# A change to a kernel

A Trainium2 kernel in raw Bass. Each change is traced through the code before it is run; then its result is given, and at the end why.

## The inputs

From the reference program:

~~~python
D_MODEL = 1024
BATCH = 1
SEQ = 1024
DEPTH = 1
DEC_BATCH = 8
DEC_SEQ = 4
PAST_LEN = 8192
PAGE_SIZE = 128
HEAD_DIM = 64
D_A = D_MODEL // 2
N_HEADS_A = D_A // HEAD_DIM
DILATED_PATTERNS = ((128, 1), (512, 4), (2048, 16))
MAX_WINDOW = max(w for w, _ in DILATED_PATTERNS)
BAND_BLOCK = 128
POOL_WINDOWS = (2, 4, 8, 16)
N_POOL_GROUPS = len(POOL_WINDOWS)
D_B = D_MODEL // 4
POOL_GROUP_DIM = D_B // N_POOL_GROUPS
POOL_BUF = max(POOL_WINDOWS) - 1
D_C = D_MODEL // 4
N_HEADS_C = D_C // HEAD_DIM
N_MEM = 256
D_MIX = D_A + D_B + D_C
D_IN = 3 * D_A + D_B + D_C
SPLITS = (D_A, 2 * D_A, 3 * D_A, 3 * D_A + D_B)
N_EXPERT_GROUPS = 4
EXPERTS_PER_GROUP = 8
TOP_K_INNER = 2
D_EXPERT = D_MODEL // 4
DN_ALPHA = (2.0 * DEPTH) ** 0.25
DN_BETA = (8.0 * DEPTH) ** -0.25
LN_EPS = 1e-5
ATTN_SCALE = HEAD_DIM ** -0.5
kernel_name = "hymba_dilated_pool_hmoe_step"
~~~

The reference program's inputs, by name, type and shape:

~~~text
x_prompt: float32 [1, 1024, 1024]
x_sample: float32 [8, 4, 1024]
cache_win_k: float32 [1, 8, 2048, 8, 64]
cache_win_v: float32 [1, 8, 2048, 8, 64]
state_pool: float32 [1, 8, 15, 256]
cache_mem_k: float32 [1, 8, 256, 4, 64]
cache_mem_v: float32 [1, 8, 256, 4, 64]
mem_prompt: float32 [1, 256, 1024]
w_in: float32 [1, 1024, 2048]
w_mem_kv: float32 [1, 1024, 512]
w_pool: float32 [1, 4, 64, 64]
pool_scale: float32 [1, 256]
w_o: float32 [1, 1024, 1024]
ln1_g: float32 [1, 1024]
ln1_b: float32 [1, 1024]
ln2_g: float32 [1, 1024]
ln2_b: float32 [1, 1024]
w_r1: float32 [1, 1024, 4]
b_r1: float32 [1, 4]
w_r2: float32 [1, 4, 1024, 8]
b_r2: float32 [1, 4, 8]
w_gate: float32 [1, 4, 8, 1024, 256]
w_up: float32 [1, 4, 8, 1024, 256]
w_down: float32 [1, 4, 8, 256, 1024]
~~~

## The kernel

This version passes the check below. Parts that the changes do not touch are left out, as marked.

~~~python
from contextlib import ExitStack
import concourse.bass as bass
import numpy as np
from concourse import mybir
F32 = mybir.dt.float32
F32R = mybir.dt.float32r
U32 = mybir.dt.uint32
ALU = mybir.AluOpType
ACT = mybir.ActivationFunctionType
AX = mybir.AxisListType
P = 128
D = 1024
KT = D // P
# ... lines 14 to 17 left out
CH = SEQ // P + 1
# ... lines 19 to 21 left out
N_MEM = 256
# ... lines 23 to 49 left out
def shape_constants():
# ... lines 51 to 72 left out
    small = np.concatenate([np.eye(P), tri, np.ones((P, P)), iota, inv.reshape(P, 34),
# ... lines 74 to 76 left out
    return {"c_table": table.astype(f), "c_sample": sample.astype(f), "c_small": small.astype(f)}
class Steps:
    def __init__(self, eng, sem):
        self.eng, self.sem, self.n = eng, sem, 0
# ... lines 81 to 84 left out
def build(nc, I, O):
    ctx = ExitStack()
    with ctx:
        def sem(name):
            return ctx.enter_context(nc.semaphore(name))
        def overlay(name, off, a, b):
            with ExitStack() as place:
                if off:
                    place.enter_context(nc.sbuf_tensor(name + "_before", [P, off], F32))
# ... lines 94 to 107 left out
        PS = ctx.enter_context(nc.psum_tensor("psum", [P, 8 * 512], F32))
        CS = ctx.enter_context(nc.sbuf_tensor("consts", [P, 4 * P + 34 + 2 * CH], F32))
        ST = ctx.enter_context(nc.sbuf_tensor("stats", [P, 420], F32))
        h1_d = nc.dram_tensor("h1_d", [TOK, D], F32, kind="Internal").ap()
        pair_d = nc.dram_tensor("pair_d", [NPAIR, D], F32, kind="Internal").ap()
        def at(off, *dims):
# ... lines 114 to 117 left out
            elif len(dims) == 3:
                v = v.rearrange("p (a b c) -> p a b c", a=dims[0], b=dims[1])
            elif len(dims) == 4:
                v = v.rearrange("p (a b c d) -> p a b c d", a=dims[0], b=dims[1], c=dims[2])
            return v
        def bank(n):
            return PS[:, 512 * n:512 * n + 512]
        ident, tri, ones, iota = (CS[:, P * n:P * n + P] for n in range(4))
        pool_inv = CS[:, 4 * P:4 * P + 34].rearrange("p (a b) -> p a b", a=2)
        tok1 = CS[:, 4 * P + 34:4 * P + 34 + CH]
        valid = CS[:, 4 * P + 34 + CH:4 * P + 34 + 2 * CH]
        QT, KTT, QC, UH = at(0, 4, TOK), at(4224, 4, TOK), at(8448, 2, TOK), 16
        V = at(10560, CH, D_A)
        KM, VM = at(15168, 2, N_MEM), at(15680, 2, D_C)
# ... lines 132 to 138 left out
        MT = at(39568, KT, N_MEM)
# ... lines 140 to 146 left out
        PMS, PTM = at(49296, N_MEM), at(49552, 2, P)
# ... lines 148 to 169 left out
        MN, DEN, RD = ST[:, 0:96], ST[:, 96:192], ST[:, 192:288]
# ... lines 171 to 187 left out
        s_w = [sem(f"s_w{g}") for g in range(5)]
        s_mem, s_state = sem("s_mem"), sem("s_state")
        s_proj, s_hi, s_lo = sem("s_proj"), sem("s_hi"), sem("s_lo")
        s_pe_d, s_pe_a = sem("s_pe_d"), sem("s_pe_a")
        s_copy = [sem(f"s_copy{i}") for i in range(2)]
        s_store = sem("s_store")
        s_pool = sem("s_pool")
        s_tb = [sem(f"s_tb{i}") for i in range(2)]
        s_ring = [sem(f"s_ring{i}") for i in range(2)]
        s_S, s_min, s_exp = sem("s_S"), sem("s_min"), sem("s_exp")
# ... lines 198 to 204 stand in the diff
        s_std, s_h1 = sem("s_std"), sem("s_h1")
        s_ht, s_hte, s_rt = sem("s_ht"), sem("s_hte"), sem("s_rt")
        s_h1d = sem("s_h1d")
        s_M, s_rank, s_oh, s_ohx, s_idx = sem("s_M"), sem("s_rank"), sem("s_oh"), sem("s_ohx"), sem("s_idx")
        s_rx, s_ra = sem("s_rx"), sem("s_ra")
        s_pair, s_flag, s_gv, s_gs = (sem(n) for n in ("s_pair", "s_flag", "s_gv", "s_gs"))
        s_gf = [[sem(f"s_gf{i}_{h}") for h in range(2)] for i in range(4)]
        s_wd = [sem(f"s_wd{i}") for i in range(5)]
        s_gx = [sem(f"s_gx{i}") for i in range(5)]
        s_past = sem("s_past")
# ... lines 215 to 231 left out
        def row_sum(c):
# ... lines 233 to 235 left out
            return PS[:, 1024 * (j % 4):1024 * (j % 4) + 1024]
# ... lines 237 to 249 left out
        def parts(high, low, *ix):
            return tuple(t[(slice(None),) + ix] for t in (high, low))
# ... lines 252 to 269 left out
        for m in range(2):
            proj.append((KM[:, m, :], lambda k, m=m: WF[0][:, k, m * P:m * P + P], lambda k: MT[:, k, :], W_G["m"], 1.0, P, N_MEM))
        for m in range(2):
            proj.append((VM[:, m, :], lambda k, m=m: MT[:, k, m * P:m * P + P], lambda k: WF[0][:, k, 256:512], W_G["m"], 1.0, P, N_MEM))
        NPROJ = len(proj)
        last_of = {g: max(n for n, t in enumerate(proj) if t[3] == g) for g in range(5)}
        def proj_out(n, copy):
            d, _, _, _, _, m, w = proj[n]
            src = bank(n % 8)[0:m, 0:w]
            if isinstance(d, tuple):
                copy(d[0], src[:, 0:w - SMP])
                return copy(d[1], src[:, w - SMP:w].rearrange("p (b t) -> p b t", t=DT))
            return copy(d, src)
# ... lines 283 to 286 left out
        splits = []
        for k in range(KT):
            splits += [(s_xk[k], 32, XF[:, k, :], XH[:, k, :], XL[:, k, :]),
                       (s_xk[k], 32, WF[0][:, k, :], WH[0][:, k, :], WL[0][:, k, :])]
        for g in (1, 2, 3):
            sl = W_SLOT[g]
            splits += [(s_w[g], 16) + tuple(t[sl][:, k:k + 2, :] for t in (WF, WH, WL)) for k in range(0, KT, 2)]
        splits_of = {0: range(0, 2 * KT), 1: range(2 * KT, 2 * KT + 4), 2: range(2 * KT + 4, 2 * KT + 8), 3: range(2 * KT + 8, 2 * KT + 12)}
        def rounded_part(act, j):
            load, count, full, high, _ = splits[j]
            act.wait_ge(load, count)
            nc.scalar.copy(high, full).then_inc(s_hi, 1)
        def rest(dve, j):
            _, _, full, high, low = splits[j]
            dve.wait_ge(s_hi, j + 1)
            nc.vector.tensor_tensor(low, full, high.bitcast(F32), ALU.subtract).then_inc(s_lo, 1)
        def splits_after(n):
            for g in (2, 3):
                q = n // 2 - (last_of[g - 2] // 2 + 1)
                if 0 <= q < 4:
                    return [splits_of[g][q]]
            return []
        def wo_parts(k):
            return WO[:, k, :], WOH[:, k, :], WOL[:, k, :]
        def cat_parts(c):
# ... lines 312 to 320 stand in the diff
            nb = i + 1 if kind == "w" else 2
            unit_items.append(list(range(len(items), len(items) + (nb + 1) // 2)))
            items += [(u, list(range(b0, min(b0 + 2, nb))), nb) for b0 in range(0, nb, 2)]
        NI = len(items)
        on_act = [units[u][0] == "w" or n % 2 == 1 for n, (u, _, _) in enumerate(items)]
        copied = [sum(on_act[m] == on_act[n] for m in range(n + 1)) for n in range(NI)]
        def item_done(eng, n):
            if on_act[n]:
                eng.wait_ge(s_Ta, copied[n])
            else:
                eng.wait_ge(s_Td, copied[n])
        extra = {u: [] for u in range(-1, NU)}
# ... lines 333 to 342 left out
        xlist = [e for u in range(-1, NU) for e in extra[u]]
        xnum = {e: n for n, e in enumerate(xlist)}
        xbank = {e: 6 + (u + 1) % 2 for u in range(-1, NU) for e in extra[u]}
        x_before = [sum(len(extra[w]) for w in range(-1, u)) for u in range(NU)]
        ring_user = [e for e in xlist if e[0] in ("ss", "pv", "ms", "mpv")]
        ring_no = {e: n for n, e in enumerate(ring_user)}
        def ring_dmas(e):
            return sum(4 if t < 3 else 1 for t in pv_tiles(e[2])) if e[0] == "pv" else 1
        def pv_tiles(p):
            return range(2 * p, min(2 * p + 2, NVT))
        def ring_ready(eng, e):
# ... lines 354 to 360 stand in the diff
            elif hp == 0:
                proj_done(sp, n_x - 1)
            for s in range(2):
                sp.dma_start(TB[hp % 2][s], I["c_table"][2 * hp + s]).then_inc(s_tb[hp % 2], 16)
        def ring_load(n, e):
            off = RING[n % 2]
            if e[0] == "ss":
                return [at(off, 4, 4 * KC)], [I["winkT"][e[1]].rearrange("p a n -> p a n")]
            if e[0] == "pv":
                dst = at(off, 2, 4, 512)
# ... lines 371 to 382 left out
            if e[0] == "ms":
                return [at(off, 2, DB * N_MEM)], [I["memkT"]]
# ... lines 385 to 404 left out
        def transposed_out(eng, copy, n):
# ... lines 406 to 408 left out
            return copy(PTB[n % 4].rearrange("p a b -> p (a b)")[:, 0:w], bank(4 + n % 2)[:, 0:w])
# ... lines 410 to 415 left out
        def _(sp):
            xv = I["xT"].rearrange("(k p) n -> p k n", p=P)
            wv = I["w_in"]
            for k in range(KT):
                sp.dma_start(XF[:, k, :], xv[:, k, :]).then_inc(s_xk[k], 16)
                sp.dma_start(WF[0][:, k, :], wv[0][:, k, :]).then_inc(s_xk[k], 16)
                if k == 1:
                    sp.dma_start(CS[:, :], I["c_small"]).then_inc(s_const, 16)
# ... lines 424 to 471 left out
            sp.dma_start(WO[:, 0:4, :], wo[:, 0:4, :]).then_inc(s_wo[0], 16)
            sp.wait_ge(s_xp, xnum[("mpv",)] + 1)
            sp.dma_start(WO[:, 4:8, :], wo[:, 4:8, :]).then_inc(s_wo[1], 16)
            item_done(sp, NI - 1)
            item_done(sp, NI - 2)
            sp.wait_ge(s_OB, NU)
# ... lines 478 to 485 left out
            for c in range(CH):
# ... lines 487 to 500 left out
                if c == 6:
                    sp.wait_ge(s_lo, len(splits) + CH)
# ... lines 503 to 555 left out
        def _(pe):
            def mm(out, lhsT, rhs, start, stop):
                return nc.tensor.matmul(out, lhsT, rhs, start=start, stop=stop, skip_group_check=True)
            def product(n, k):
                _, lt, rh, g, _, m, w = proj[n]
                out, l, r = bank(n % 8)[0:m, 0:w], lt(k), rh(k)
                if g == 4:
                    return mm(out, l, r, k == 0, k == KT - 1)
                mm(out, l[0], r[0], k == 0, False)
                mm(out, l[0], r[1], False, False)
                return mm(out, l[1], r[0], False, k == KT - 1)
# ... lines 567 to 576 left out
                if g == 4:
                    pe.wait_ge(s_w[4], 16)
                    pe.wait_ge(s_mem, 16)
                proj_done(pe, n - 8)
                for k in range(KT):
                    last = product(n, k)
                last.then_inc(s_proj, 1)
            proj_done(pe, NPROJ - 1)
            pe.wait_ge(s_const, 16)
            def scores(u):
# ... lines 587 to 594 stand in the diff
                    for s in range(2):
                        h = slice(64 * s, 64 * s + 64)
                        q = (QT if kind == "w" else QC)[h, hp, i * P:i * P + P]
                        k = (KTT if kind == "w" else KM)[h, hp, a:a + w]
                        o = score_at(u, s) + a
                        last = mm(PS[:, o:o + w], q, k, True, True)
                        if a + w == width:
                            last.then_inc(s_S, 1)
            def transposes(n):
                u, blocks, _ = items[n]
# ... lines 605 to 609 left out
                for j, kb in enumerate(blocks):
                    for s in range(2):
                        last = nc.tensor.transpose(b[:, (2 * j + s) * P:(2 * j + s) * P + P], SP[(u % 3) * 2 + s][:, kb * P:kb * P + P], ident)
                last.then_inc(s_T, 1)
            def values(n):
                u, blocks, nb = items[n]
                kind, hp, i = units[u]
# ... lines 617 to 622 left out
                for j, kb in enumerate(blocks):
                    for s in range(2):
                        c = (2 * hp + s) * HD
                        v = (V if kind == "w" else VM)[:, kb, c:c + HD]
                        last = mm(b[64 * s:64 * s + 64, 0:P], v, PTB[n % 4][:, 2 * j + s, :], kb == 0, kb == nb - 1)
                last.then_inc(s_PV, 1)
            def x_step(e, u):
# ... lines 630 to 635 left out
                if e[0] == "knew":
                    for m in range(4):
                        last = nc.tensor.transpose(bx[0:SMP, m * P:m * P + P], KTT[:, m, SEQ:TOK], ident)
                elif e[0] == "pool":
                    pe.wait_ge(s_pool, e[1] // 2 + 1)
                    if e[1] < 4:
                        t, hf = e[1] // 2, e[1] % 2
                        for g in range(2):
                            r = slice(64 * g, 64 * g + 64)
                            last = mm(bx[r, 0:512], WPL2[r, t, :], PA[r, t, UH + 512 * hf:UH + 512 * hf + 512], True, True)
                    else:
                        for t in range(2):
                            for g in range(2):
                                r = slice(64 * g, 64 * g + 64)
                                last = mm(bx[r, t * SMP:t * SMP + SMP], WPL2[r, t, :], SA[r, t, :, PB:PB + DT], True, True)
                elif e[0] == "ss":
                    g, kc = e[1] // 4, e[1] % 4
                    ring_ready(pe, e)
                    if e[1] == 0:
                        pe.wait_ge(s_qb, 1)
                    kt = at(RING[ring_no[e] % 2], 4, 4, KC)
                    for hp in range(4):
                        for b in range(4):
                            last = mm(bx[32 * b:32 * b + 32, 0:KC], QBD[:, g, hp, b, :], kt[:, hp, b, :], hp == 0, hp == 3)
                    if kc == 3:
                        for hp in range(4):
                            for b in range(4):
                                last = mm(bx[32 * b:32 * b + 32, KC:KC + SMP], QBD[:, g, hp, b, :], KTT[:, hp, SEQ:TOK], hp == 0, hp == 3)
                elif e[0] == "st":
                    _, g, hf = e
                    pe.wait_ge(s_srd, 1 + g)
                    for j in range(4):
                        t = 4 * hf + j
                        m = P if t < NVT else SMP
                        last = nc.tensor.transpose(bx[0:m, j * P:j * P + P], SS[:, g, t * P:t * P + m], ident)
                elif e[0] == "pv":
                    _, g, p = e
                    ring_ready(pe, e)
                    vt = at(RING[ring_no[e] % 2], 2, 4, 512)
                    for t in pv_tiles(p):
                        for b in range(4):
                            last = mm(bx[32 * b:32 * b + 32, :], PTS[:, g, t, 32 * b:32 * b + 32], vt[:, t % 2, b, :],
                                      t == 2 * p, p < 3 and t == 2 * p + 1)
                    if p == 3:
                        for b in range(4):
                            last = mm(bx[32 * b:32 * b + 32, :], PTS[0:SMP, g, NVT, 32 * b:32 * b + 32], V[0:SMP, CH - 1, :], False, True)
                elif e[0] in ("ot", "mo"):
                    for hp in range(4):
                        last = nc.tensor.transpose(bx[:, hp * P:hp * P + P], OA[:, hp * P:hp * P + P], ident)
                elif e[0] == "ms":
                    ring_ready(pe, e)
                    km = at(RING[ring_no[e] % 2], 2, DB, N_MEM)
                    for j in range(4):
                        for n in range(4):
                            hp, b = n // 2, 2 * j + n % 2
                            last = mm(bx[32 * j:32 * j + 32, 0:N_MEM], QBM[:, hp, b, :], km[:, hp, b, :], n == 0, n == 3)
                elif e[0] == "mt":
                    pe.wait_ge(s_srd, 3)
                    for t in range(2):
                        last = nc.tensor.transpose(bx[:, t * P:t * P + P], PMS[:, t * P:t * P + P], ident)
                else:
                    ring_ready(pe, e)
                    vm = at(RING[ring_no[e] % 2], DB, 2, D_C)
                    for o in range(2):
                        for t in range(2):
                            for j in range(4):
                                last = mm(bx[32 * j:32 * j + 32, D_C * o:D_C * o + D_C], PTM[:, t, 32 * j:32 * j + 32],
                                          vm[:, 2 * j + o, t, :], t == 0, t == 1)
                last.then_inc(s_xp, 1)
            for e in extra[-1]:
                x_step(e, -1)
# ... lines 707 to 714 stand in the diff
                        values(n - 1)
                for e in extra[u]:
                    x_step(e, u)
            values(NI - 1)
            pe.wait_ge(s_OB, NU)
            def mix(c, n, ks):
                if n == 0 and c >= 2 and ks[0] == 0:
                    pe.wait_ge(s_r, c - 1)
                m = rows(c)
                pe.wait_ge(s_lo, len(splits) + c + 1)
                o = PS[0:m, 1024 * (c % 2) + 512 * n:1024 * (c % 2) + 512 * n + 512]
                for k in ks:
# ... lines 727 to 733 stand in the diff
                if n and ks[-1] == KT - 1:
                    last.then_inc(s_mix, 1)
            def h1_transposes(c):
                pe.wait_ge(s_h1, c + 1)
                m = rows(c)
                for hf in range(2):
                    if c >= 1:
                        pe.wait_ge(s_hte, 2 * (c - 1) + hf + 1)
                    for j in range(4):
                        k = 4 * hf + j
                        last = nc.tensor.transpose(bank(4 + hf)[:, j * P:j * P + m], H1[0:m, c, k * P:k * P + P], ident[0:m, 0:m])
                    last.then_inc(s_ht, 1)
            def router(c):
# ... lines 747 to 749 left out
                elif c < CH - 1:
                    pe.wait_ge(s_M, c)
                pe.wait_ge(s_hte, 2 * c + 2)
                for k in range(KT):
                    last = mm(logits(c), H1T[:, k, 0:m], WRT[:, k, :], k == 0, k == KT - 1)
                last.then_inc(s_rt, 1)
            def rank(c):
# ... lines 757 to 761 left out
                mm(o, tri[0:m, 0:m], RM[c % 2][0:m, :], True, False)
                mm(o, ones[:, 0:m], RMP[c % 3], False, True).then_inc(s_rank, 1)
            def positions(c):
                m = rows(c)
                pe.wait_ge(s_oh, 2 * c + 1)
                mm(bank(2)[:, 0:NE], OH[2 * c][0:m, :], RVT[0][0:m, c, :], c == 0, c == CH - 1)
                pe.wait_ge(s_oh, 2 * c + 2)
                mm(bank(2)[:, 0:2 * NE].rearrange("p (a e) -> p a e", a=2), OH[2 * c + 1][0:m, :],
                   RVT[1][0:m, c, :].unsqueeze(1).broadcast_to([m, 2, NE]), False, c == CH - 1).then_inc(s_ohx, 1)
            def gates(c):
                m = rows(c)
                for k in range(2):
# ... lines 774 to 782 stand in the diff
                if c >= 2:
                    rank(c - 2)
                mix(c, 0, second)
                if c:
                    h1_transposes(c - 1)
                mix(c, 1, first)
                if c:
                    router(c - 1)
                mix(c, 1, second)
            rank(CH - 2)
# ... lines 793 to 798 stand in the diff
            pe.wait_ge(s_gv, 1)
            for c in range(CH - 1):
                gates(c)
            rank(CH - 1)
            positions(CH - 1)
# ... lines 804 to 813 stand in the diff
                    pe.wait_ge(s_xl, 2 * e)
                for hf in range(2):
                    for j in range(4):
                        k = 4 * hf + j
                        last = nc.tensor.transpose(bank(hf)[:, j * P:j * P + CAP], XG[e % 5][0:CAP, k * P:k * P + P], ident[0:CAP, 0:CAP])
                    last.then_inc(s_tp, 1)
            def gate_up(e):
                pe.wait_ge(s_xl, 2 * e + 2)
                if e >= 2:
                    pe.wait_ge(s_av, e - 1)
                o = bank(2 + e % 2)[0:CAP, :]
                xh, xl, wh, wl = XGH[e % 2], XGL[e % 2], GUH[e % 2], GUL[e % 4]
                for k in range(KT):
                    if k % 2 == 0:
                        pe.wait_ge(s_wl, 4 * e + k // 2 + 1)
                    mm(o, xh[:, k, :], wh[:, k, :], k == 0, False)
                    mm(o, xh[:, k, :], wl[:, k, :], False, False)
                    last = mm(o, xl[:, k, :], wh[:, k, :], False, k == KT - 1)
                    if k % 4 == 3:
                        last.then_inc(s_gu, 1)
            def active_transposes(e):
# ... lines 835 to 837 left out
                for f in range(2):
                    last = nc.tensor.transpose(bank(6)[:, f * P:f * P + CAP], ACTV[e % 2][0:CAP, f * P:f * P + P], ident[0:CAP, 0:CAP])
                last.then_inc(s_tt, 1)
            def down(e):
                pe.wait_ge(s_at, e + 1)
                pe.wait_ge(s_wd[e % 5], 16 * (e // 5 + 1))
                for n in range(2):
                    if e:
                        pe.wait_ge(s_yd, 2 * (e - 1) + n + 1)
                    for f in range(2):
                        last = mm(bank(4 + n)[0:CAP, :], AT[e % 2][:, f, 0:CAP], WD[e % 5][:, f, 512 * n:512 * n + 512], f == 0, f == 1)
# ... lines 849 to 858 left out
            with overflow(pe):
                pe.wait_ge(s_yd, 2 * NE)
                with pe.Fori(0, BLOCKS) as b:
                    for n in range(2 * CH):
                        pe.wait_ge(o_oh, b * 2 * CH + (n + 1))
                        mm(bank(1)[:, 0:4], OOH[n % 4], OVAL[:, n % 2, n // 2, :], n == 0, n == 2 * CH - 1).then_inc(o_ohx, 1)
                    pe.wait_ge(o_g, b * 16 + 16)
                    for hf in range(2):
                        for j in range(4):
                            k = 4 * hf + j
                            last = nc.tensor.transpose(bank(hf)[:, j * P:j * P + P], XG[0][:, k * P:k * P + P], ident)
                        last.then_inc(o_tp, 1)
                    pe.wait_ge(o_w, b * 32 + 32)
                    pe.wait_ge(o_xgt, b * 2 + 2)
                    for n in range(4):
                        for k in range(KT):
                            last = mm(bank(2)[:, n * P:n * P + P], GUF[0][:, k, n * P:n * P + P], OXGT[:, k, :], k == 0, k == KT - 1)
                    last.then_inc(o_gu, 1)
                    pe.wait_ge(o_at, b + 1)
                    for n in range(2):
                        for f in range(2):
                            last = mm(bank(4 + n), AT[0][:, f, :], WD[0][:, f, 512 * n:512 * n + 512], f == 0, f == 1)
                    last.then_inc(o_y, 1)
# ... lines 882 to 887 stand in the diff
                if j >= 4:
                    pe.wait_ge(s_f1, PE_SUM[j - 4] + 1)
                for n in range(2):
                    o = row_sum(c)[0:m, 512 * n:512 * n + 512]
                    mm(o, ident[0:m, 0:m], YP[c][0:m, 0, 512 * n:512 * n + 512], True, False)
                    last = mm(o, ident[0:m, 0:m], YP[c][0:m, 1, 512 * n:512 * n + 512], False, True)
                last.then_inc(s_ysum, 1)
        @block.scalar
        def _(act):
            for j in range(splits_of[1][-1] + 1):
                rounded_part(act, j)
            for n in range(1, NPROJ, 2):
                act.wait_ge(s_proj, n + 1)
                proj_out(n, lambda to, src: nc.scalar.activation(to, src, ACT.Copy, scale=proj[n][4])).then_inc(s_pe_a, 1)
                for j in splits_after(n):
                    rounded_part(act, j)
            def evac(n):
                if on_act[n]:
                    act.wait_ge(s_T, n + 1)
                    transposed_out(act, nc.scalar.copy, n).then_inc(s_Ta, 1)
            def exps(u, s):
                kind, hp, i = units[u]
                w = P * (i + 1) if kind == "w" else N_MEM
                x = 2 * u + s
                act.wait_ge(s_min, x + 1 if kind == "w" else 2 * u + 2)
                sp = SP[(u % 3) * 2 + s]
                if kind == "c":
                    act.wait_ge(s_T, unit_items[u - 3][-1] + 1)
                src = sp[:, 0:w] if kind == "w" else PS[:, score_at(u, s):score_at(u, s) + w]
                nc.scalar.activation(sp[:, 0:w], src, ACT.Exp, scale=-1.0, bias=MN[:, x:x + 1],
                                     accum_out=DEN[:, x:x + 1]).then_inc(s_exp, 1)
            def x_act(e):
                if e in (("ss", 3), ("ss", 7)):
                    g = e[1] // 4
                    act.wait_ge(s_smin, g + 1)
                    nc.scalar.activation(SS[:, g, 0:NK + SMP], SS[:, g, 0:NK + SMP], ACT.Exp, scale=-1.0,
                                         bias=SMN[:, g:g + 1], accum_out=SDEN[:, g:g + 1]).then_inc(s_sexp, 1)
                if e == ("ms",):
                    act.wait_ge(s_smin, 3)
                    nc.scalar.activation(PMS, bank(xbank[e])[:, 0:N_MEM], ACT.Exp, scale=-1.0,
                                         bias=SMN[:, 2:3], accum_out=SDEN[:, 2:3]).then_inc(s_sexp, 1)
            def o_out(u):
                kind, hp, i = units[u]
                act.wait_ge(s_PV, unit_items[u][-1] + 1)
# ... lines 932 to 967 stand in the diff
                for hf in range(2):
                    act.wait_ge(s_ht, 2 * c + hf + 1)
                    if c >= 1:
                        act.wait_ge(s_rt, c)
                    nc.scalar.copy(H1T[:, 4 * hf:4 * hf + 4, 0:m],
                                   bank(4 + hf).rearrange("p (j n) -> p j n", j=4)[:, :, 0:m]).then_inc(s_hte, 1)
            def exponents(c0, c1):
                c = slice(c0, c1)
                turn = 2 if c1 == CH else 0
                act.wait_ge(s_rx, turn + 1)
# ... lines 978 to 980 left out
            def weights_rounded(e):
                if e >= 2:
                    act.wait_ge(s_gu, 2 * (e - 1))
                for q in range(4):
# ... lines 985 to 987 left out
                    nc.scalar.copy(GUH[e % 2][:, k, :], GUF[e % 4][:, k, :]).then_inc(s_wh, 1)
            for c in range(CH):
# ... lines 990 to 992 left out
                if c == CH - 1:
                    act.wait_ge(s_lo, len(splits) + CH)
# ... lines 995 to 1000 left out
                if c + 4 < CH:
                    cat_rounded(c + 4)
            nc.scalar.activation(MV2[:, 2, 3:4], EPSC, ACT.Exp).then_inc(s_root, 1)
            h1t_copy(CH - 1)
            def tokens_rounded(e):
                for hf in range(2):
# ... lines 1007 to 1009 left out
                    nc.scalar.copy(XGH[e % 2][:, 4 * hf:4 * hf + 4, :],
# ... lines 1011 to 1016 left out
            def active_out(e):
# ... lines 1018 to 1020 left out
                nc.scalar.copy(AT[e % 2][:, :, 0:CAP], bank(6)[:, 0:2 * P].rearrange("p (a n) -> p a n", a=2)[:, :, 0:CAP]).then_inc(s_at, 1)
# ... lines 1022 to 1033 left out
            with overflow(act):
                with act.Fori(0, BLOCKS) as b:
                    for hf in range(2):
                        act.wait_ge(o_tp, b * 2 + (hf + 1))
                        nc.scalar.copy(OXGT[:, 4 * hf:4 * hf + 4, :], bank(hf).rearrange("p (j n) -> p j n", j=4)).then_inc(o_xgt, 1)
# ... lines 1039 to 1055 left out
        def _(dve):
            step = Steps(dve, s_dve)
# ... lines 1058 to 1068 left out
            def mins(u, s):
                kind, hp, i = units[u]
                x = 2 * u + s
                ps = PS[:, score_at(u, s):]
                if kind == "w":
                    dve.wait_ge(s_S, x + 1)
                    if i == 0:
                        dve.wait_ge(s_tb[hp % 2], 32 * (hp // 2 + 1))
                    if u >= 3 and s == 0:
                        dve.wait_ge(s_T, unit_items[u - 3][-1] + 1)
                    w = P * (i + 1)
                    V_.tensor_tensor_reduce(SP[(u % 3) * 2 + s][:, 0:w], ps[:, 0:w], TB[hp % 2][s][:, SEQ - w:SEQ],
# ... lines 1081 to 1087 stand in the diff
                    dve.wait_ge(s_T, n + 1)
                    transposed_out(dve, V_.tensor_copy, n).then_inc(s_Td, 1)
            def divided(u, s):
                kind, hp, i = units[u]
                w = P * (i + 1) if kind == "w" else N_MEM
                x = 2 * u + s
                if kind == "c" and s == 0:
                    return
                first = x if kind == "w" else x - 1
                dve.wait_ge(s_exp, x + 1)
                V_.reciprocal(RD[:, first:x + 1], DEN[:, first:x + 1]).then_inc(s_rd, x + 1 - first)
                dve.wait_ge(s_rd, x + 1)
                for y in range(first, x + 1):
                    p = SP[(u % 3) * 2 + y % 2][:, 0:w]
                    V_.tensor_scalar(p, p, RD[:, y:y + 1], None, ALU.mult).then_inc(s_norm, 1)
# ... lines 1103 to 1114 left out
            def x_out(e):
# ... lines 1116 to 1120 left out
                elif e[0] == "pool":
# ... lines 1122 to 1127 left out
                elif e[0] == "ss":
# ... lines 1129 to 1135 left out
                    else:
# ... lines 1137 to 1139 left out
                        V_.tensor_reduce(SMN[:, g:g + 1], SS[:, g, 0:NK + SMP], AX.X, ALU.min).then_inc(s_smin, 1)
                        pending.append((g, NK + SMP, SS[:, g, :]))
                elif e[0] == "st":
                    _, g, hf = e
# ... lines 1144 to 1148 left out
                elif e[0] == "pv":
# ... lines 1150 to 1153 left out
                elif e[0] == "ot":
# ... lines 1155 to 1161 left out
                elif e[0] == "ms":
                    V_.tensor_reduce(SMN[:, 2:3], bx[:, 0:N_MEM], AX.X, ALU.min).then_inc(s_smin, 1)
                    normalise(2, N_MEM, PMS)
                    dve.wait_ge(s_srd, 3)
                    dve.sem_inc(s_xe, 1)
                elif e[0] == "mt":
                    V_.tensor_copy(PTM.rearrange("p a b -> p (a b)"), bx[:, 0:2 * P]).then_inc(s_xe, 1)
                elif e[0] == "mpv":
# ... lines 1170 to 1179 left out
            pending = []
            for e in extra[-1]:
                x_out(e)
            for u in range(2):
                for s in range(2):
                    mins(u, s)
            for s in range(2):
                divided(0, s)
            for u in range(NU):
                for e in pending:
# ... lines 1190 to 1200 stand in the diff
                for e in extra[u]:
# ... lines 1202 to 1210 stand in the diff
                x, h = XR[c % 2][0:m, :], H1[0:m, c, :]
                mu, std = MV[0:m, c, 0:1], MV[0:m, c, 2:3]
                dve.wait_ge(s_mix, c + 1)
                dve.wait_ge(s_x[c % 2], 16 * (c // 2 + 1))
                V_.scalar_tensor_tensor(x, x, ALPHA, PS[0:m, 1024 * (c % 2):1024 * (c % 2) + 1024], ALU.mult, ALU.add).then_inc(s_r, 1)
                dve.wait_ge(s_r, c + 1)
                for hf in range(2):
                    last = V_.bn_stats(BN[0:m, 0, 6 * hf:6 * hf + 6], x[:, 512 * hf:512 * hf + 512])
                step(last)
                V_.bn_aggr(MV[0:m, c, 0:2], BN[0:m, 0, :]).then_inc(s_mv, 1)
# ... lines 1221 to 1223 left out
                V_.scalar_tensor_tensor(h, x, mu, GB[0:m, 0, :], ALU.subtract, ALU.mult).then_inc(s_t, 1)
# ... lines 1225 to 1228 left out
            def chosen(c):
# ... lines 1230 to 1238 left out
                step(V_.tensor_reduce(p, g4, AX.X, ALU.max))
# ... lines 1240 to 1242 left out
                step(V_.tensor_reduce(a, rl, AX.X, ALU.max))
                step(V_.scalar_tensor_tensor(rs, rl, a, down_, ALU.is_equal, ALU.mult))
                step(V_.tensor_reduce(p, rs, AX.X, ALU.max))
                step(V_.tensor_scalar(first, rs, p, None, ALU.is_equal))
                step(V_.scalar_tensor_tensor(rl, first, -2.0 * MASKED, rl, ALU.mult, ALU.add))
                step(V_.tensor_reduce(b, rl, AX.X, ALU.max))
                step(V_.scalar_tensor_tensor(rs, rl, b, down_, ALU.is_equal, ALU.mult))
                step(V_.tensor_reduce(p, rs, AX.X, ALU.max))
# ... lines 1251 to 1269 left out
            def weights_rest(e, quarters=range(4)):
                for q in quarters:
                    dve.wait_ge(s_wh, 4 * e + q + 1)
                    k = slice(2 * q, 2 * q + 2)
                    V_.tensor_tensor(GUL[e % 4][:, k, :], GUF[e % 4][:, k, :], GUH[e % 2][:, k, :].bitcast(F32), ALU.subtract).then_inc(s_wl, 1)
            def wide(x, n):
                return x.unsqueeze(2).broadcast_to([P, x.shape[1], n])
            def differences(c0, c1):
                c = slice(c0, c1)
                step(V_.tensor_tensor(L1[:, c, :], L1[:, c, :], wide(m1[:, c], NG), ALU.subtract))
                dve.sem_inc(s_rx, 1)
                step(V_.tensor_tensor(W2[:, c], v2[:, c], v1[:, c], ALU.subtract))
                dve.sem_inc(s_rx, 1)
            def gate_values(c0, c1):
# ... lines 1284 to 1287 left out
                step(V_.tensor_reduce(p_, L1[:, c, :], AX.X, ALU.add))
# ... lines 1289 to 1297 left out
            for c in range(CH):
# ... lines 1299 to 1303 left out
                if c + 4 < CH:
                    cat_rest(c + 4)
# ... lines 1306 to 1316 left out
            def gates_out():
# ... lines 1318 to 1320 left out
                step(V_.tensor_reduce(NB[:, 0:1], CNT, AX.X, ALU.max))
                V_.tensor_scalar(FLAG, NB[:, 0:1], float(CAP), None, ALU.is_gt).then_inc(s_flag, 1)
            def tokens_rest(e):
                for hf in range(2):
                    dve.wait_ge(s_xh, e * 2 + (hf + 1))
                    V_.tensor_tensor(XGL[e % 2][:, 4 * hf:4 * hf + 4, :], bank(hf).rearrange("p (j n) -> p j n", j=4)[:, :, 0:CAP],
                                     XGH[e % 2][:, 4 * hf:4 * hf + 4, :].bitcast(F32), ALU.subtract).then_inc(s_xl, 1)
# ... lines 1328 to 1358 left out
            with overflow(dve):
# ... lines 1360 to 1376 left out
                ostep(V_.tensor_reduce(RX[:, 0, 0:BLOCKS] if BLOCKS <= NE else RX.rearrange("p c e -> p (c e)")[:, 0:BLOCKS], OTMP, AX.X, ALU.add))
# ... lines 1378 to 1380 left out
                ostep(V_.tensor_tensor(OPRE[0], OPRE[1], NB, ALU.subtract))
                for k in range(2):
                    ostep(V_.tensor_tensor(RX, RE[k], OPRE[0].unsqueeze(1).broadcast_to([P, CH, NE]), ALU.mult))
                    ostep(V_.tensor_reduce(m1, RX, AX.X, ALU.add))
# ... lines 1385 to 1392 left out
                with dve.Fori(0, BLOCKS) as b:
# ... lines 1394 to 1397 left out
                    bstep(V_.tensor_scalar(OPOS, OPOS, float(CAP), None, ALU.subtract), 1)
# ... lines 1399 to 1429 left out
        def _(pool):
            step = Steps(pool, s_pl)
# ... lines 1432 to 1442 left out
            pool.wait_ge(s_dve, 2)
# ... lines 1444 to 1455 left out
            for t in range(2):
                for g in range(2):
# ... lines 1458 to 1460 left out
                    step(G.tensor_tensor(PA[r, t, UH:UH + 16], PA[r, t, UH:UH + 16], UP[r, t, UH:UH + 16], ALU.subtract))
                    step(G.tensor_scalar(PA[r, t, UH + 16:UH + SEQ], src[r, t, UH + 16:UH + SEQ], pool_inv[r, t, 16:17], None, ALU.mult))
                    step(G.tensor_tensor(PA[r, t, UH + 16:UH + SEQ], PA[r, t, UH + 16:UH + SEQ], UP[r, t, UH + 16:UH + SEQ], ALU.subtract))
                pool.sem_inc(s_pool, 1)
            for t in range(2):
                for g in range(2):
# ... lines 1467 to 1469 left out
                    step(G.tensor_tensor(SA[r, t, :, PB:PB + DT], SA[r, t, :, PB:PB + DT], US[r, t, :, PB:PB + DT], ALU.subtract))
# ... lines 1471 to 1473 left out
                for hp in range(4):
                    for s in range(2):
                        r = slice(64 * s, 64 * s + 64)
                        step(G.tensor_copy(QBD[r, g, hp, :, (2 * hp + s) * DT:(2 * hp + s) * DT + DT],
                                           QT[r, hp, SEQ + 16 * g:SEQ + 16 * g + 16].rearrange("p (b t) -> p b t", t=DT)))
            for hp in range(2):
                for s in range(2):
                    for h in range(2):
                        r = slice(64 * s, 64 * s + 64)
                        c = h * 16 + (2 * hp + s) * DT
# ... lines 1484 to 1490 stand in the diff
                pool.wait_ge(s_wol, k + 1)
            pool.wait_ge(s_mix, CH)
            for sl in range(2):
                last = G.memset(XG[sl], 0.0)
            last.then_inc(s_zero, 1)
            pool.wait_ge(s_zero, 1)
            pool.wait_ge(s_idx, 1)
            pool.wait_ge(s_h1d, 16 * CH)
            def await_(sem_, count):
                pool.wait_ge(sem_, count)
# ... lines 1501 to 1538 left out
_OUT = {"y": (TOK, D), "kT": (D_A, SEQ), "v": (SEQ, D_A), "uT": (D_B, PB), "kmT": (D_C, N_MEM), "vm": (N_MEM, D_C),
        "win_k_s": (DB, WB, D_A), "win_v_s": (DB, WB, D_A), "poolT_s": (P, 2 * DB, PB)}
def laid_out(i):
# ... lines 1542 to 1545 left out
    mk = a["cache_mem_k"][0].reshape(DB, N_MEM, 2, 2, HD).transpose(3, 4, 2, 0, 1).reshape(P, 2, DB * N_MEM)
    out = {
        "x": x, "xT": x.T, "memT": a["mem_prompt"][0].T.reshape(KT, P, N_MEM).transpose(1, 0, 2), "stateT": a["state_pool"][0].transpose(2, 0, 1).reshape(2, P, DB, PB).transpose(1, 0, 2, 3).reshape(P, 2 * DB, PB),
        "winkT": wk, "memkT": mk,
        "cache_win_k": a["cache_win_k"].reshape(DB, WB, D_A), "cache_win_v": a["cache_win_v"].reshape(DB, WB, D_A),
        "cache_mem_v": a["cache_mem_v"].reshape(DB, N_MEM, D_C),
# ... lines 1552 to 1569 left out
def kernel(**inputs):
# ... lines 1571 to 1574 left out
    ins = {n: nc.dram_tensor(n, a.shape, F32, kind="ExternalInput").ap() for n, a in arrays.items()}
    outs = {n: nc.dram_tensor("out_" + n, s, F32, kind="ExternalOutput").ap() for n, s in _OUT.items()}
# ... lines 1577 to 1579 left out
~~~

## The check

Each version is built for the chip and then run in the instruction-level simulator with its race detector on. The run must end, and the outputs must be finite and agree with the reference within bounds. A version can fail by a data race, a semaphore race, a deadlock, NaN or inf, wrong values, a read of memory that it has not written, or a refusal by the build. The simulator fills memory that was never written with NaN and refuses most reads of bytes that still belong to an earlier tile. The race detector takes semaphore waits and drains, with what follows from them, as order. Queue order serves between TensorE's matmuls and transposes, except in the row-tile case below; on another engine it does not order a compute instruction's write after an earlier compute instruction's read, whatever the distance. It also counts as data races, when nothing orders them, two engines on one PSUM bank and 32-partition quadrant, reads included; two matmuls from different row tiles of one tiling mode into one bank and quadrant; and two Pool instructions in which different Q7 cores both read or both write the same 16 partitions, the cores being counted from each operand's start partition. A wait on an engine's compute instruction covers its earlier compute instructions. Most reads of SBUF or PSUM bytes last written under another tensor's name are refused, padding included.

## Change 1, to the kernel above

~~~diff
--- before.py
+++ after.py
@@ -198,7 +198,7 @@
         s_rd, s_norm = sem("s_rd"), sem("s_norm")
         s_T, s_Td, s_Ta, s_PV, s_OB = sem("s_T"), sem("s_Td"), sem("s_Ta"), sem("s_PV"), sem("s_OB")
         s_xp, s_xe, s_sexp, s_smin, s_srd = sem("s_xp"), sem("s_xe"), sem("s_sexp"), sem("s_smin"), sem("s_srd")
-        s_dve, s_pl, s_qb, s_wol = (sem(n) for n in ("s_dve", "s_pl", "s_qb", "s_wol"))
+        s_dve, s_pl, s_qb, s_wol, s_wor = (sem(n) for n in ("s_dve", "s_pl", "s_qb", "s_wol", "s_wor"))
         s_wo = [sem(f"s_wo{i}") for i in range(2)]
         s_gb, s_mix, s_r, s_mv, s_t = (sem(n) for n in ("s_gb", "s_mix", "s_r", "s_mv", "s_t"))
         s_x = [sem(f"s_x{i}") for i in range(2)]
@@ -312,9 +312,10 @@
             m = rows(c)
             blocks = (t[:, D * c:D * c + KT * m].rearrange("p (k n) -> p k n", k=KT) for t in (CATH, CATL))
             return (CAT[:, :, c * P:c * P + m],) + tuple(blocks)
-        WO_SPLIT_AT = {40: (0,), 41: (1,), 42: (2,), 43: (3,), 44: (4,), 45: (5,), 46: (6,), 47: (7,)}
+        WO_SPLIT_AT = {40: 0, 42: 1, 44: 2, 46: 3}
+        WO_EARLY = len(WO_SPLIT_AT)
         units = [("w", hp, i) for hp in range(4) for i in range(8)] + [("c", hp, i) for hp in range(2) for i in range(8)]
-        NU = len(units)
+        NU, W_UNITS = len(units), 32
         items = []
         unit_items = []
         for u, (kind, hp, i) in enumerate(units):
@@ -354,7 +355,11 @@
             n = ring_no[e]
             eng.wait_ge(s_ring[n % 2], 16 * sum(ring_dmas(f) for f in ring_user[n % 2:n + 1:2]))
         def score_at(u, s):
-            return 512 * s + 1024 * (u % 2) if units[u][0] == "c" else 1024 * s
+            return 512 * (u % 4) + 256 * s if units[u][0] == "c" else 1024 * s
+        def to_score(u):
+            return [u + 2] if u < W_UNITS - 2 else [u + 2, u + 3] if u == W_UNITS - 2 else [u + 3] if u + 3 < NU else []
+        def to_exp(u):
+            return [u + 1] if u < W_UNITS - 1 else [u + 1, u + 2] if u == W_UNITS - 1 else [u + 2] if u + 2 < NU else []
         def load_table(sp, hp):
             if hp >= 2:
                 sp.wait_ge(s_min, 2 * 8 * (hp - 1))
@@ -587,8 +592,8 @@
                 kind, hp, i = units[u]
                 if u and units[u - 1][0] == "w":
                     pe.wait_ge(s_min, 2 * u)
-                if kind == "c" and units[u - 2][0] == "c":
-                    pe.wait_ge(s_exp, 2 * (u - 1))
+                if u >= W_UNITS + 4:
+                    pe.wait_ge(s_exp, 2 * (u - 3))
                 width = P * (i + 1) if kind == "w" else N_MEM
                 for a in range(0, width, 512):
                     w = min(512, width - a)
@@ -707,8 +712,8 @@
             scores(0)
             scores(1)
             for u in range(NU):
-                if u + 2 < NU:
-                    scores(u + 2)
+                for v in to_score(u):
+                    scores(v)
                 for n in unit_items[u]:
                     transposes(n)
                     if n:
@@ -727,7 +732,10 @@
                     cat_h, cat_l = (t[:, k, :] for t in cat_parts(c)[1:])
                     wo_h, wo_l = (t[:, 512 * n:512 * n + 512] for t in wo_parts(k)[1:])
                     if c == 0 and n == 0:
-                        pe.wait_ge(s_wol, k + 1)
+                        if k < WO_EARLY:
+                            pe.wait_ge(s_wol, k + 1)
+                        else:
+                            pe.wait_ge(s_wor, k - WO_EARLY + 1)
                     mm(o, cat_h, wo_h, k == 0, False)
                     mm(o, cat_h, wo_l, False, False)
                     last = mm(o, cat_l, wo_h, False, k == KT - 1)
@@ -774,9 +782,9 @@
                     last = mm(bank(7)[:, 320:320 + NE], OH[2 * c + k][0:m, :], RVG[k][0:m, c, :],
                               c == 0 and k == 0, c == CH - 1 and k == 1)
                 return last
-            def busy(n):
+            def busy(out, n):
                 for _ in range(n):
-                    mm(bank(4), ident, CS[:, 0:4 * P], True, True)
+                    mm(out, ident, CS[:, 0:4 * P], True, True)
             first, second = range(0, 2), range(2, KT)
             for c in range(CH):
                 mix(c, 0, first)
@@ -793,6 +801,8 @@
             pe.wait_ge(s_r, CH - 1)
             for c in range(CH - 2):
                 positions(c)
+            pe.wait_ge(s_hte, 2 * (CH - 1))
+            busy(bank(4), 4)
             h1_transposes(CH - 1)
             router(CH - 1)
             positions(CH - 2)
@@ -804,10 +814,9 @@
             counts = bank(7)[:, CH * NE:CH * NE + NE]
             mm(counts, ones, RMP[(CH - 1) % 3], False, False)
             mm(counts, ones[0:SMP, :], RM[(CH - 1) % 2][0:SMP, :], False, True)
-            busy(4)
+            busy(bank(4), 4)
             pe.wait_ge(s_gv, 2)
             gates(CH - 1).then_inc(s_gs, 1)
-            busy(1)
             def gather_transposes(e):
                 pe.wait_ge(s_gx[e % 5], 16 * (e // 5 + 1))
                 if e:
@@ -882,6 +891,7 @@
             with pe.Else():
                 pe.nop()
             pe.wait_ge(s_yd, 2 * NE)
+            busy(bank(6), 14)
             for j, c in enumerate(PE_SUM):
                 m = rows(c)
                 pe.wait_ge(s_yp[c], 16)
@@ -932,36 +942,43 @@
                 if (kind, hp, i) in (("w", 2, 0), ("c", 0, 0)):
                     act.wait_ge(s_xp, xnum[("pool", 4) if kind == "w" else ("pv", 1, 3)] + 1)
                 nc.scalar.copy(CAT[:, hp + (0 if kind == "w" else 6), i * P:i * P + P], bank(6 + u % 2)[:, 0:P]).then_inc(s_OB, 1)
+            def wo_rounded(k):
+                act.wait_ge(s_wo[k // 4], 16)
+                full, high, _ = wo_parts(k)
+                nc.scalar.copy(high, full).then_inc(s_hi, 1)
             exps(0, 0)
             exps(0, 1)
             for u in range(NU):
                 mine = unit_items[u]
                 small = len(mine) == 1
-                for s in range(2):
-                    if small and u + 1 < NU:
-                        exps(u + 1, s)
+                if small:
+                    for v in to_exp(u):
+                        for s in range(2):
+                            exps(v, s)
                 for j, n in enumerate(mine):
                     evac(n)
                     if j == 0 and u:
                         o_out(u - 1)
-                    for s in range(2):
-                        if not small and j == min(2 * s, len(mine) - 1):
-                            exps(u + 1, s)
+                    for v in to_exp(u):
+                        for s in range(2):
+                            if not small and j == min(2 * s, len(mine) - 1):
+                                exps(v, s)
                 for e in extra[u]:
                     x_act(e)
-                for k in WO_SPLIT_AT.get(u, ()):
-                    act.wait_ge(s_wo[k // 4], 16)
+                if u in WO_SPLIT_AT:
                     act.wait_ge(s_S, 2 * 32)
                     act.wait_ge(s_store, 16 * (6 + 2 * DB))
-                    full, high, _ = wo_parts(k)
-                    nc.scalar.copy(high, full).then_inc(s_hi, 1)
+                    wo_rounded(WO_SPLIT_AT[u])
             o_out(NU - 1)
             def cat_rounded(c):
                 act.wait_ge(s_OB, NU)
                 act.wait_ge(s_xe, len(xlist))
                 full, high, _ = cat_parts(c)
                 nc.scalar.copy(high, full).then_inc(s_hi, 1)
-            for c in range(4):
+            cat_rounded(0)
+            for k in range(WO_EARLY, KT):
+                wo_rounded(k)
+            for c in range(1, 4):
                 cat_rounded(c)
             def h1t_copy(c):
                 m = rows(c)
@@ -1081,7 +1098,7 @@
                                             1.0, 3e38, ALU.add, ALU.min, MN[:, x:x + 1]).then_inc(s_min, 1)
                 elif s:
                     dve.wait_ge(s_S, x + 1)
-                    both = PS[:, score_at(u, 0):score_at(u, 0) + 1024].rearrange("p (a n) -> p a n", a=2)[:, :, 0:N_MEM]
+                    both = PS[:, score_at(u, 0):score_at(u, 0) + 2 * N_MEM].rearrange("p (a n) -> p a n", a=2)
                     V_.tensor_reduce(MN[:, x - 1:x + 1], both, AX.X, ALU.min).then_inc(s_min, 2)
             def evac(n):
                 if not on_act[n]:
@@ -1190,11 +1207,21 @@
                     normalise(*e)
                 pending.clear()
                 mine = unit_items[u]
+                if u >= W_UNITS:
+                    for s in range(2):
+                        if u + 1 < NU:
+                            divided(u + 1, s)
+                    evac(mine[0])
+                    for v in to_score(u):
+                        for s in range(2):
+                            mins(v, s)
+                    mine = []
                 for j, n in enumerate(mine):
                     evac(n)
-                    for s in range(2):
-                        if u + 2 < NU and j == min(2 * s, len(mine) - 1):
-                            mins(u + 2, s)
+                    for v in to_score(u):
+                        for s in range(2):
+                            if j == min(2 * s, len(mine) - 1):
+                                mins(v, s)
                     for s in range(2):
                         if u + 1 < NU and j == min(2 * s + 1, len(mine) - 1):
                             divided(u + 1, s)
@@ -1202,9 +1229,14 @@
                     x_out(e)
             def cat_rest(c):
                 full, high, low = cat_parts(c)
-                dve.wait_ge(s_hi, len(splits) + KT + c + 1)
+                dve.wait_ge(s_hi, len(splits) + (KT if c else WO_EARLY) + c + 1)
                 V_.tensor_tensor(low, full, high.bitcast(F32), ALU.subtract).then_inc(s_lo, 1)
-            for c in range(4):
+            cat_rest(0)
+            for k in range(WO_EARLY, KT):
+                full, high, low = wo_parts(k)
+                dve.wait_ge(s_hi, len(splits) + 1 + k + 1)
+                V_.tensor_tensor(low, full, high.bitcast(F32), ALU.subtract).then_inc(s_wor, 1)
+            for c in range(1, 4):
                 cat_rest(c)
             def first_norm(c):
                 m = rows(c)
@@ -1484,7 +1516,7 @@
                         step(G.tensor_copy(QBM[r, hp, :, c:c + DT].rearrange("p (b o) t -> p b o t", o=2)[:, :, h, :],
                                            QC[r, hp, SEQ:TOK].rearrange("p (b o t) -> p b o t", o=2, t=DT)[:, :, h, :]))
             pool.sem_inc(s_qb, 1)
-            for k in range(KT):
+            for k in range(WO_EARLY):
                 full, high, low = wo_parts(k)
                 pool.wait_ge(s_hi, len(splits) + k + 1)
                 G.tensor_tensor(low, full, high.bitcast(F32), ALU.subtract).then_inc(s_wol, 1)
~~~

### Trace

1. The hunks in order.
 - A semaphore `s_wor` is added.
 - `WO_SPLIT_AT` keeps four entries, at units 40, 42, 44 and 46. `WO_EARLY` = 4 and `W_UNITS` = 32.
 - `score_at` for kind "c" goes from `512 * s + 1024 * (u % 2)` to `512 * (u % 4) + 256 * s`. `to_score` and `to_exp` are new.
 - `scores` has a new `s_exp` wait from u = 36, and its caller loops over `to_score`.
 - `mix` waits on `s_wol` for k < 4 and on `s_wor` after that.
 - `busy` takes an output. It writes bank 4 before `h1_transposes(CH - 1)` and before the last gates, and bank 6 before the pair sums.
 - ScalarE issues `exps` through `to_exp` and rounds WO parts 4 to 7 after `cat_rounded(0)`.
 - VectorE reads both heads as 512 contiguous columns, has a separate branch for u >= 32, and computes four WO remainders itself.
 - Pool computes four remainders instead of eight.

2. PE order through `to_score`. The calls before the loop cover units 0 and 1. Trip u = 0 gives [2], u = 29 gives [31], u = 30 gives [32, 33], u = 31 gives [34], u = 44 gives [47], and u = 45 gives []. Every unit appears once, in rising order. `s_S` therefore rises by 2 per unit, and the waits on `x + 1` still name the right unit.

3. Reuse of score banks between units. "c" units 32, 33, 34 and 35 take banks 0, 1, 2 and 3. Before 32, `pe.wait_ge(s_min, 2 * u)` asks for 64, so all "w" score reads are over; the "w" exponentials read `sp`, not PSUM. Unit 36 returns to bank 0 and waits for `s_exp` >= 66, which should mean unit 32. Whether that count does mean unit 32 depends on issue order, taken up in step 5.

4. Can the two heads of one "c" unit share a bank? Take u = 32. The loop `for s in range(2)` sets `h = slice(64 * s, 64 * s + 64)`.
 - s = 0: lhsT is `QC[0:64, 0, 0:128]`, rhs is `KM[0:64, 0, 0:256]`, and the output is PS columns 0 to 255 on all 128 partitions.
 - s = 1: the operands start at partition 64, and the output is PS columns 256 to 511.
 
 A bank holds 512 fp32 columns, so both outputs lie in bank 0, in all four quadrants. The contraction is 64 rows in each, so these are row tiles 0 and 64 of one tiling mode. The Trainium skill's PSUM page says that two TensorE writes from different row tiles of one tiling mode into one bank and quadrant collide, and that software must synchronise them. Between the two the code has only `last.then_inc(s_S, 1)`, with no `pe.wait_ge` on the first. Queue order does not serve across row tiles. The old formula gave `512 * s`, a different bank per head, and the "w" form `1024 * s` does so as well. The conflict occurs in every "c" unit, at 33 in bank 1, at 34 in bank 2 and at 47 in bank 3. This is a PSUM conflict.

5. ScalarE order of `exps` at u = 31. Unit 31 has i = 7, nb = 8, so four items and `small` is false. `to_exp(31)` is [32, 33]. At j = 0 the loops issue `exps(32, 0)` and `exps(33, 0)`; at j = 2 they issue `exps(32, 1)` and `exps(33, 1)`. The increments of `s_exp` from 64 are thus 65 for (32, 0), 66 for (33, 0), 67 for (32, 1) and 68 for (33, 1). On VectorE, `divided(32, 1)` has x = 65, waits for `s_exp` >= 66, and reads `DEN[:, 64:66]`. The count 66 is met by (33, 0), before (32, 1) has written `DEN[:, 65:66]` or its half of `SP`. The reciprocal and the multiply are unordered with that write. This is a second data race. It also weakens the wait of unit 36 from step 3, since 66 no longer covers (32, 1), which reads bank 0.

6. Does the same interleaving touch `s_min`? At u = 30, which has four items, `mins(32, 0)` and `mins(33, 0)` do nothing, because a "c" unit works only under `elif s:`. At j = 2, `mins(32, 1)` precedes `mins(33, 1)`, each adding 2. The counts are 66 and 68, in order.

7. A circular wait in this part? `exps(33, 0)` needs `s_min` >= 68, which VectorE gives in its trip 30, and `s_T` past unit 30, whose transposes PE issues before trip 31. At u = 32, ScalarE `exps(34, s)` needs `s_T` of unit 31, and `mins(34)` is issued in VectorE's trip 31. `scores(36)` at PE trip 33 needs 66 increments, all of which ScalarE issues by trip 31. VectorE in trip 32 does `divided(33)`, then its evacuation, then `mins(35)`, and PE issues `scores(35)` first in trip 32. No cycle shows before the conflict.

8. Reads of the score pair: `2 * N_MEM` = 512 columns from `score_at(u, 0)`, rearranged to [P, 2, 256]. That is exactly one bank and matches the two heads. VectorE waits for `s_S` >= x + 1, both heads. ScalarE waits for `s_min` >= 2u + 2, so it follows VectorE's read of the bank. The SP slot of unit u is (u % 3), and `exps` waits for the transposes of u - 3. Those close.

9. WO counts. Let S = `len(splits)`. `s_hi` goes to S + 4 for parts 0 to 3, S + 5 for `cat_rounded(0)`, S + 6 to S + 9 for parts 4 to 7, and S + 10 for cat 1. `cat_rest(0)` waits for S + 4 + 0 + 1 = S + 5. The remainder k = 4 waits for S + 1 + 5 = S + 6, and k = 7 for S + 9. `cat_rest(1)` waits for S + 8 + 2 = S + 10. All agree. Beyond the first S, `s_lo` counts only the cat remainders. `mix` waits for `s_wor` >= 1 at k = 4 and 4 at k = 7, which matches. Pool's four waits end at S + 4. Some consumers of these counts stand in left-out lines; nothing printed contradicts them.

10. `busy`. The four matmuls before `h1_transposes(CH - 1)` overwrite bank 4 after `s_hte` >= 2 * (CH - 1), which covers ScalarE's copies of chunk CH - 2. The 14 matmuls into bank 6 follow `s_yd` >= 2 * NE; its last reader `active_out` precedes the down products that depend on `s_at`. Both close on the main path. The operands `ident` and `CS` are legal as before.

11. Weighing. The row-tile conflict of step 4 holds on every schedule and is met first, at `scores(32)`. The `s_exp` misorder of step 5 comes slightly later and is also a data race. Neither depends on an unseen line. The forecast is that the race detector will report a data race, first as a PSUM bank conflict between the s = 0 and s = 1 matmuls of unit 32.

Verdict before the run: it fails with a data race (chance of passing: 3 in 100).

### Result

The version failed with a data race.

~~~text
PsumBankConflict: PSUM bank conflict (core 0): PE WRITE(psum) and the earlier PE WRITE(psum) both use PSUM bank 0, partitions 0-31, and nothing orders them: the earlier instruction is PE instruction #1973 and engine PE is only synchronized with PE instructions through #1952. PSUM collision: two Tensor Engine matmuls from different row tiles (stationary operands at SBUF partitions 0 and 64, tiling mode 64x128) write the same PSUM bank quadrant (partitions 0-127 and 0-127) without ordering. The PE array runs different row tiles of one tiling mode concurrently; on trn2 this is NRT error 1004 (PSUM_COLLISION) at 4 or more fp32 columns per matmul and silently wrong sums at 1-2 columns.
Prior Instruction I-3000 :  PE Matmult wait:S[s_min]>=64 out=[dt.float32@psum_set:[[4096, 128], [1, 256]]] in=[dt.float32@front_set+15168:[[18576, 64], [1, 256]], dt.float32@front_set+8448:[[18576, 64], [1, 128]]] start_tensor_calc=True stop_tensor_calc=True tile_size=(64, 128) tile_position=(0, 0)  update:S[s_S]++1
Current Instruction I-3001 :  PE Matmult out=[dt.float32@psum_set+256:[[4096, 128], [1, 256]]] in=[dt.float32@front_set+1204032:[[18576, 64], [1, 256]], dt.float32@front_set+1197312:[[18576, 64], [1, 128]]] start_tensor_calc=True stop_tensor_calc=True tile_size=(64, 128) tile_position=(64, 0)  update:S[s_S]++1
~~~

## Trying a fix

Step 4 found this: I-3000 and I-3001 are the s = 0 and s = 1 matmuls of unit 32, row tiles 0 and 64 in bank 0. The one-bank layout stays, so the second head must wait for the first. Step 5's interleaved `exps` order is mended too.

~~~diff
--- before.py
+++ after.py
@@ -600,4 +600,6 @@
                     for s in range(2):
                         h = slice(64 * s, 64 * s + 64)
+                        if kind == "c" and s:
+                            pe.wait_ge(s_S, 2 * u + 1)
                         q = (QT if kind == "w" else QC)[h, hp, i * P:i * P + P]
                         k = (KTT if kind == "w" else KM)[h, hp, a:a + w]
@@ -962,5 +964,5 @@
                     for v in to_exp(u):
                         for s in range(2):
-                            if not small and j == min(2 * s, len(mine) - 1):
+                            if not small and j == min(2 * max(s, v - u - 1), len(mine) - 1):
                                 exps(v, s)
                 for e in extra[u]:
~~~

For a "c" unit `s_S` is 2u + 1 once its first head completes, so the new wait orders the two row tiles and cannot deadlock. At u = 31, `exps` now runs (32, 0), (32, 1), (33, 0), (33, 1), so 66 again means unit 32. Its inputs come from trips 30 and earlier, and no total changes. The remaining risk lies in the moved WO parts and `busy` outputs, whose neighbours are partly left out. Chance of passing: 86 in 100.

The patched version passed the check.

The pass bears out the row-tile fault of step 4. It does not prove the `exps` hunk, which no run tested alone. The simulator passed the patched version, which was not run on a chip. The patch cures the fault. It gives up the overlap of the two heads' score matmuls in each "c" unit, and keeps one bank per unit. The other place to mend is `score_at`, with a bank per head.

## Why change 1 failed

The deciding rule is that queue order does not serve across row tiles of one tiling mode that write one bank and quadrant. It stands in the check's text, in the message and on the Trainium skill's PSUM page. Before the change, `score_at` gave each head its own bank, so no wait was needed.

A chip would be harmed: the PSUM page measured error 1004 at 4 or more fp32 columns, and these matmuls write 256.

The trace in hindsight. The forecast before the first run was right, and step 4 decided it.

Step 5 recounts correctly, but the first run stopped before that order could show (not run). In the patched version both heads of unit 32 come before those of unit 33, so the count 66 covers unit 32 again, for `divided(32, 1)` and for unit 36.

The first result settles step 4 only. Step 9 noted left-out consumers of the counts. The pass of the patched version keeps those lines and supports step 9 in the simulator, as it does the `busy` accesses of step 10.

To carry over. When PSUM outputs are packed more tightly, compare the start partitions of the operands of matmuls that now share a bank and quadrant: different row tiles of one tiling mode need a wait or an explicit drain between them, or separate banks or quadrants.
